# A change to a kernel

A Trainium2 kernel in raw Bass. Each change is traced through the code before it is run; then its result is given, and at the end why.

## The inputs

From the reference program:

~~~python
D_MODEL = 1024
BATCH = 1
SEQ = 128
DEPTH = 2
DEC_BATCH = 1
DEC_SEQ = 2048
PAST_LEN = 128
GRID_W = 64
D_MIX = D_MODEL
BRANCH_W = D_MIX // 4
Q_BLOCK = 128
ROPE_THETA = 10000.0
EPS = 1e-6
MLA_V = 64
MLA_HEADS = BRANCH_W // MLA_V
MLA_NOPE = 64
MLA_ROPE = 32
MLA_QK = MLA_NOPE + MLA_ROPE
MLA_Q_RANK = 192
MLA_KV_RANK = 128
MLA_W = MLA_HEADS * MLA_V
SSD_P = 64
SSD_HEADS = BRANCH_W // SSD_P
SSD_W = SSD_HEADS * SSD_P
SSD_GROUPS = 2
SSD_N = 64
SSD_CONV = 3
SSD_CHUNK = 128
SSD_CONV_CH = SSD_W + 2 * SSD_GROUPS * SSD_N
CF_W = BRANCH_W
CF_K = 31
GQA_HD = 64
GQA_HEADS = BRANCH_W // GQA_HD
GQA_KV_HEADS = 2
GQA_W = GQA_HEADS * GQA_HD
SPLITS = (MLA_Q_RANK, MLA_KV_RANK, MLA_ROPE, MLA_W,
          SSD_CONV_CH, 2 * SSD_HEADS, SSD_W,
          CF_W, CF_W, CF_W,
          GQA_W, GQA_KV_HEADS * GQA_HD, GQA_KV_HEADS * GQA_HD, GQA_W)
IN_W = sum(SPLITS)
kernel_name = 'hybrid_diffusion_mla_ssd_conformer_gqa'
~~~

The reference program's inputs, by name, type and shape:

~~~text
x_prompt: float32 [1, 128, 1024]
x_sample: float32 [1, 2048, 1024]
cache_mla_ckv: float32 [1, 2, 128, 128]
cache_mla_krope: float32 [1, 2, 128, 32]
cache_gqa_k: float32 [1, 2, 128, 2, 64]
cache_gqa_v: float32 [1, 2, 128, 2, 64]
state_ssd: float32 [1, 2, 2, 4, 64, 64]
c: float32 [1, 1024]
c_ctx: float32 [1024]
w_mod: float32 [2, 1024, 3072]
b_mod: float32 [2, 3072]
norm_g: float32 [2, 1024]
w_in: float32 [2, 1024, 2920]
w_out: float32 [2, 1024, 1024]
mla_q_norm_g: float32 [2, 192]
mla_w_uq: float32 [2, 192, 384]
mla_kv_norm_g: float32 [2, 128]
mla_w_ukv: float32 [2, 128, 512]
mla_q_head_g: float32 [2, 96]
mla_k_head_g: float32 [2, 96]
ssd_conv_w: float32 [2, 3, 512]
ssd_conv_b: float32 [2, 512]
ssd_dt_bias: float32 [2, 2, 4]
ssd_a_log: float32 [2, 2, 4]
ssd_d: float32 [2, 4]
ssd_norm_g: float32 [2, 256]
cf_conv_w: float32 [2, 31, 256]
cf_conv_b: float32 [2, 256]
cf_ln_g: float32 [2, 256]
cf_ln_b: float32 [2, 256]
gqa_q_g: float32 [2, 64]
gqa_k_g: float32 [2, 64]
~~~

## The kernel

This version passes the check below. Parts that the changes do not touch are left out, as marked.

~~~python
from contextlib import ExitStack
import numpy as np
import concourse.bass as bass
from concourse import mybir
F32 = mybir.dt.float32
F32R = mybir.dt.float32r
I32 = mybir.dt.int32
ALU = mybir.AluOpType
ACT = mybir.ActivationFunctionType
AX = mybir.AxisListType
P = 128
D = 1024
DC = D // P
DEPTH = 2
LAT = 2048
NLAT = LAT // P
NT = NLAT + 1
CTX = NT - 1
# ... lines 19 to 26 left out
IN_W = 2920
QR, KVR, ROPE, NOPE, QK, HD = 192, 128, 32, 64, 96, 64
# ... lines 29 to 34 left out
        row = np.repeat(np.arange(LAT // GRID_W), GRID_W).astype(np.float32)
# ... lines 36 to 46 left out
START = 1
class Chain:
    def __init__(self, eng, sem, per=0, n=0):
        self.eng, self.sem, self.base, self.per, self.k = eng, sem, n * per if per else 0, per, 0
# ... lines 51 to 54 left out
    def go(self, ins):
        self.k += 1
        ins.then_inc(self.sem, 1)
    def tile(self, n):
        assert self.k in (0, self.per), (self.sem, self.k)
        self.base, self.k = n * self.per, 0
    def end(self):
        assert self.k in (0, self.per), (self.sem, self.k)
class Lagged(Chain):
    def __call__(self, ins):
        self.k += 1
        ins.then_inc(self.sem, 1)
        if self.k > 1:
            self.eng.wait_ge(self.sem, self.base + self.k - 1 + START)
    def settle(self):
        self.eng.wait_ge(self.sem, self.base + self.k + START)
def emit(ins, sem, eng, value):
    ins.then_inc(sem, 1)
    eng.wait_ge(sem, value + START)
def rsqrt_steps(dve, step, y, v, t):
    step(dve.tensor_scalar(y.bitcast(I32), v.bitcast(I32), -0.5, 1597463007.0, ALU.mult, ALU.add))
    for _ in range(3):
        step(dve.scalar_tensor_tensor(t, y, -0.5, y, ALU.mult, ALU.mult))
# ... lines 78 to 83 stand in the diff
    def sb(self, name, shape, dt=F32):
        return self.x.enter_context(self.nc.sbuf_tensor(f"{self.tag}_{name}", shape, dt))
    def ps(self, name, shape):
        return self.x.enter_context(self.nc.psum_tensor(f"{self.tag}_{name}", shape, F32))
# ... lines 88 to 98 stand in the diff
        s = Scope(nc, x, "const")
        made, stored = s.sem("made"), s.sem("stored")
        zeros = s.sb("zeros", [32, 2304])
        block = s.block()
# ... lines 103 to 118 left out
        def _(sp):
            sp.wait_ge(made, 11 + START)
            for h in range(4, NH):
# ... lines 122 to 198 stand in the diff
def rope_steps(pool, step, t1, t2, src, cos, sin):
    h = src.shape[1]
    def over_heads(tab):
        return tab.unsqueeze(1).broadcast_to([P, h, tab.shape[-1]])
    step(pool.tensor_tensor(t1, src, over_heads(cos), ALU.mult))
    q = src.shape[-1] // 4
    for b in range(2):
# ... lines 206 to 216 stand in the diff
        gkv = s.sb("gkv", [P, KVR])
# ... lines 218 to 224 stand in the diff
        junk = s.sb("junk", [P, D])
        pss, pv, pr, ptmp = (s.sb(n, [P, 1]) for n in ("pss", "pv", "pr", "ptmp"))
# ... lines 227 to 253 left out
        XY = s.sb("XY", [P, 4, P + 2 * hx])
# ... lines 255 to 260 left out
        fb = s.sb("fb", [P, 2])
        QST = s.sb("QST", [QK, 4, P])
# ... lines 263 to 269 stand in the diff
                 "st_dt st_v3 st_v st_q st_k st_g st_gd st_xc st_yc st_out act_steps act_pre dve_steps dve_pre "
                 "taps padded hist_ready xy_ready xh_ready xc_ready conv_ready conv_steps act_hist "
                 "pool_steps").split()
        q = {n: s.sem(n) for n in names}
        block = s.block()
        @block.sync
        def _(sp):
# ... lines 277 to 283 left out
            with nc.allow_non_contiguous_dma(reason="broadcast gains"):
                sp.dma_start(wuq[:, :, :], A["mla_w_uq"][l].rearrange("(a p) n -> p a n", a=2)).then_inc(q["small"], 16)
                sp.dma_start(wukv[:, :], A["mla_w_ukv"][l]).then_inc(q["small"], 16)
                sp.dma_start(gq[:, :], A["mla_q_norm_g"][l].partition_broadcast(P)).then_inc(q["small"], 16)
                sp.dma_start(gkv[:, :], A["mla_kv_norm_g"][l].partition_broadcast(P)).then_inc(q["small"], 16)
                for h in range(8):
                    g = A["mla_q_head_g" if h < 4 else "mla_k_head_g"]
                    sp.dma_start(qkg[:, h, :], g[l].partition_broadcast(P)).then_inc(q["small"], 16)
                for h in range(6):
                    g = A["gqa_q_g" if h < 4 else "gqa_k_g"]
                    sp.dma_start(gg[:, h, :], g[l].partition_broadcast(P)).then_inc(q["small"], 16)
            def load_x(m, par):
                if not (isinstance(m, int) and m == 0):
                    sp.wait_ge(q["xn_ready"], m + START)
# ... lines 298 to 308 stand in the diff
                sp.dma_start(cb[:, :], A["ssd_conv_b"][l].rearrange("(f p) -> p f", p=P)).then_inc(q["taps"], 16)
                for f in range(2):
                    sp.dma_start(fw[:, f, :], A["cf_conv_w"][l][:, f * P:(f + 1) * P].rearrange("k p -> p k")).then_inc(q["taps"], 16)
                sp.dma_start(fb[:, :], A["cf_conv_b"][l].rearrange("(f p) -> p f", p=P)).then_inc(q["taps"], 16)
            def store_conv(m, at, width, par):
                sp.wait_ge(q["xc_ready"], m + 1 + START)
                sp.dma_start(S.XC[:, :, bass.ds(at, P + 2 * hx * width)].rearrange("f p t -> p f t"),
# ... lines 316 to 319 left out
            def tile(n, par, last, conv=True):
# ... lines 321 to 323 left out
                sp.dma_start(S.DT[bass.ds(n * P, P), :], E0[:, 352:360]).then_inc(q["st_dt"], 16)
# ... lines 325 to 337 left out
                sp.dma_start(S.G[bass.ds(n * P, P), :], GT[:, :]).then_inc(q["st_gd"], 16)
                if not last:
                    sp.wait_ge(q["qkr_ready"], n + 1 + START)
                    sp.dma_start(rp[:, :], A["rope"][bass.ds((n + 1) * P, P), :]).then_inc(q["rp_loaded"], 16)
# ... lines 342 to 345 left out
            for n, per in (("st_dt", 16), ("st_v3", 32), ("st_v", 16), ("st_q", 16), ("st_k", 16), ("st_g", 96),
                           ("st_gd", 16), ("st_xc", 16), ("st_yc", 16)):
                sp.wait_ge(q[n], per * NT + START)
            sp.wait_ge(q["st_out"], 64 + START)
        @block.scalar
        def _(act):
            step = Chain(act, q["act_steps"], 7)
            def pre(m, par):
                act.wait_ge(q["x_loaded"], (m + 1) * 16 + START)
                emit(act.activation(junk[:, :], xt[par][:, :], ACT.Square, accum_out=pss[:, :]), q["ss_ready"], act, m + 1)
                act.wait_ge(q["r_ready"], m + 1 + START)
# ... lines 357 to 368 stand in the diff
                        emit(ins, q["ht_act"], act, m + 1)
            def tile(n, par, last, conv=True):
# ... lines 371 to 373 left out
                step(act.activation(E0[:, :], b[2][:, 0:360], ACT.Copy))
# ... lines 375 to 425 left out
                for o in range(2):
                    rows = slice(o * HD, (o + 1) * HD)
# ... lines 428 to 450 left out
        def _(dve):
# ... lines 452 to 462 left out
            def conv_x(m, par, width=0):
# ... lines 464 to 469 left out
                for k in (0, 2):
                    for f in range(4):
# ... lines 472 to 474 left out
                        ins = dve.scalar_tensor_tensor(XY[:, f, 0:w_], X[:, f, k:k + w_], cw[:, f, k:k + 1], XY[:, f, 0:w_],
# ... lines 476 to 486 left out
            def conv_g(m, par, taps, width=0):
                X, w_ = TW if width else GW[par], P + 2 * hg * width
                for k in taps:
                    for f in range(2):
# ... lines 491 to 497 left out
                        ins = dve.scalar_tensor_tensor(y, X[:, f, k:k + w_], fw[:, f, k:k + 1], y, ALU.mult, ALU.add)
                        if final:
                            emit(ins, q["conv_ready"], dve, m + 1)
                        else:
                            conv(ins)
            def pre(m, par):
                pst = Chain(dve, q["dve_pre"], RSQRT + 3, m)
                dve.wait_ge(q["ss_ready"], m + 1 + START)
                pst(dve.tensor_scalar(pv[:, :], pss[:, :], 1.0 / D, EPS, ALU.mult, ALU.add))
                rsqrt_steps(dve, lambda i: pst(i) if pst.k < RSQRT else emit(i, q["r_ready"], dve, m + 1),
# ... lines 508 to 520 stand in the diff
                        emit(ins, q["ht_dve"], dve, m + 1)
                pst.end()
            def tile(n, par, last, with_conv=True):
# ... lines 524 to 560 left out
                def rows(a, b_, w_):
# ... lines 562 to 614 left out
        def _(pe):
# ... lines 616 to 622 left out
            def tokens(par, bank, parts):
                at = 0
# ... lines 625 to 636 left out
            def tile(n, par, last):
# ... lines 638 to 649 left out
                pe.transpose(b[7][:, 2 * P:3 * P], ck[:, :], K.ident[:, :]).then_inc(q["s1_done"], 1)
                pe.wait_ge(q["gates_ready"], n + START)
                tokens(par, 4, [(C_G, D_Q), (D_G, IN_W)]).then_inc(q["t2_done"], 1)
# ... lines 653 to 667 left out
                for pair in range(3):
                    mm = pe.transpose(b[5][:, pair * P:(pair + 1) * P],
                                      GR[:, 2 * pair:2 * pair + 2, :].rearrange("p h d -> p (h d)"), K.ident[:, :])
                mm.then_inc(q["s5_done"], 1)
# ... lines 672 to 678 stand in the diff
            tile(CTX, 0, True)
def cache_phase(nc, A, K, S, l):
    with ExitStack() as x:
        s = Scope(nc, x, f"cache{l}")
# ... lines 683 to 697 left out
        pt, pkv, pk, pgk = (s.ps(n, [P, 512]) for n in ("pt", "pkv", "pk", "pgk"))
        loaded, turned, copied, kv_done, sq_ready, kn_ready, kt_done, st_ready, stored, ach, dch = (
            s.sem(n) for n in ("loaded", "turned", "copied", "kv_done", "sq_ready", "kn_ready", "kt_done",
                               "st_ready", "stored", "act_steps", "dve_steps"))
        block = s.block()
# ... lines 703 to 722 left out
        def _(pe):
            pe.wait_ge(loaded, 96 + START)
            pe.transpose(pt[:, 0:P], ck[:, :], K.ident[:, :]).then_inc(turned, 1)
            pe.wait_ge(copied, 1 + START)
            pe.matmul(pkv[:, :], ckT[:, :], wukv[:, :], start=True, stop=True).then_inc(kv_done, 1)
            for h in range(2):
                pe.transpose(pgk[0:HD, h * P:(h + 1) * P], gk[:, h, :], K.ident[:, :])
            pe.wait_ge(kn_ready, 1 + START)
            for h in range(4):
                mm = pe.transpose(pk[0:QK, h * P:(h + 1) * P], KN[:, h, :], K.ident[:, :])
            mm.then_inc(kt_done, 1)
# ... lines 734 to 773 left out
def _scan_prepare(nc, A, K, S, l, dt, dA, Sb, Sp, init):
    with ExitStack() as x:
        s = Scope(nc, x, f"prep{l}")
        n8 = [P, NT, 8]
        bias = s.sb("bias", [P, 8])
# ... lines 779 to 781 left out
        pt = s.ps("pt", [P, 512])
        loaded, zeroed, s_loaded, t_ready, u_ready, ln_ready, turned, dch = (
            s.sem(n) for n in ("loaded", "zeroed", "s_loaded", "t_ready", "u_ready", "ln_ready", "turned", "dve_steps"))
        block = s.block()
        @block.sync
        def _(sp):
            with nc.allow_non_contiguous_dma(reason="narrow rows"):
                sp.dma_start(dt[:, :, :], S.DT.rearrange("(n p) c -> p n c", p=P)).then_inc(loaded, 16)
                sp.dma_start(bias[:, :], A["ssd_dt_bias"][l].rearrange("d h -> (d h)").partition_broadcast(P)).then_inc(loaded, 16)
                sp.dma_start(al[:, :], A["ssd_a_log"][l].rearrange("d h -> (d h)").partition_broadcast(P)).then_inc(loaded, 16)
                sp.wait_ge(zeroed, 1 + START)
                for dr in range(2):
                    for grp in range(2):
                        sp.dma_start(si[:, dr, grp, grp * HD:(grp + 1) * HD],
                                     A["state_ssd"][0, l, dr, 2 * grp:2 * grp + 2].rearrange("h p n -> (h p) n")).then_inc(s_loaded, 16)
        @block.gpsimd
        def _(pool):
            for i in range(2):
                pool.memset(Sb[i][:, :], 0.0)
                pool.memset(Sp[i][:, :], 0.0)
            pool.memset(si[:, :, :, :], 0.0).then_inc(zeroed, 1)
        @block.tensor
        def _(pe):
            pe.wait_ge(s_loaded, 64 + START)
            for i in range(4):
                mm = pe.transpose(pt[:, i * P:(i + 1) * P], si[:, i // 2, i % 2, :], K.ident[:, :])
            mm.then_inc(turned, 1)
        @block.scalar
        def _(act):
            act.wait_ge(t_ready, 1 + START)
            act.activation(t[:, :, :], t[:, :, :], ACT.Exp)
            act.activation(al[:, :], al[:, :], ACT.Exp).then_inc(u_ready, 1)
            act.wait_ge(t_ready, 2 + START)
            act.activation(g[:, :, :], u[:, :, :], ACT.Ln).then_inc(ln_ready, 1)
        @block.vector
        def _(dve):
            step = Chain(dve, dch)
            dve.wait_ge(loaded, 48 + START)
# ... lines 820 to 832 left out
            step(dve.scalar_tensor_tensor(dA[:, :, :], dt[:, :, :], -1.0, al[:, :].unsqueeze(1).broadcast_to(n8),
# ... lines 834 to 841 stand in the diff
    def v(ap, g):
        return ap[g * HD:(g + 1) * HD, 2 * g * HD:(2 * g + 2) * HD].rearrange("p (h d) -> p h d", h=2)
    for g, order in ((0, step.go), (1, step)):
        dec = decay[g * HD:(g + 1) * HD, 2 * g:2 * g + 2].unsqueeze(2).broadcast_to([HD, 2, HD])
# ... lines 846 to 848 left out
def _scan_backward(nc, A, K, S, l, dt, dA, Sb, Sc, init):
    W4 = 4 * HD
    AFTER, BEFORE, UPTO, FROM = range(4)
    with ExitStack() as x:
        s = Scope(nc, x, f"back{l}")
        X = [s.sb(f"X{i}", [P, 3, P]) for i in range(2)]
# ... lines 855 to 858 left out
        pt = [s.ps(f"pt{i}", [P, 512]) for i in range(2)]
        ps = [s.ps(f"ps{i}", [P, 512]) for i in range(2)]
        x_loaded = [s.sem(f"x_loaded{i}") for i in range(2)]
        stored = [s.sem(f"stored{i}") for i in range(2)]
        turned, xt_ready, xw_ready, st_done, s_ready, dch, uch, ach, first = (
            s.sem(n) for n in ("turned", "xt_ready", "xw_ready", "st_done", "s_ready", "dve_steps", "update_steps",
                               "act_steps", "first"))
        block = s.block()
# ... lines 867 to 875 left out
        def _(sp):
            def load(n, par):
                sp.dma_start(X[par][:, :, :], S.XC[0:3, :, bass.ds(conv_at(n, 1), P)].rearrange("f p t -> p f t")).then_inc(x_loaded[par], 16)
            load(CTX, 0)
            def body(k, par, cnt, n, kind):
                if kind == 0:
                    load(NLAT - 1, 1)
                else:
                    sp.wait_ge(s_ready, k + START)
                    sp.dma_start(S.SB[bass.ds(n, 1), :, :].rearrange("n p c -> p (n c)"), Sb[par][:, :]).then_inc(stored[par], 16)
# ... lines 886 to 911 left out
            def body(k, par, cnt, n, n_next, cnt_next):
                if n_next is not None:
                    turn(k + 1, 1 - par, n_next, cnt_next, not is_ctx(n))
                pe.wait_ge(xw_ready, k + 1 + START)
                pe.matmul(ps[par][:, 0:W4], XT[par][:, 2 * P:3 * P], xw[par][:, :, :].rearrange("p h d -> p (h d)"),
                          start=True, stop=True).then_inc(st_done, 1)
# ... lines 918 to 920 left out
        def _(act):
            step = Chain(act, ach, 1)
            def body(k, par, cnt, n, n_next, cnt_next):
                step.tile(k)
                act.wait_ge(turned, k + 1 + START)
                if not is_ctx(n):
                    act.wait_ge(s_ready, k - 1 + START)
                step(act.activation(ex[par][:, :], pt[par][:, 384:392], ACT.Exp))
                emit(act.activation(XT[par][:, :], pt[par][:, 0:384], ACT.Copy), xt_ready, act, k + 1)
            walk(act, body)
# ... lines 931 to 954 left out
def _scan_forward(nc, A, K, S, l, dt, dA, Sp, Sc, init):
    W4 = 4 * HD
    AFTER, BEFORE, UPTO, FROM = range(4)
    with ExitStack() as x:
        s = Scope(nc, x, f"fwd{l}")
        X = [s.sb(f"X{i}", [P, 4, P]) for i in range(2)]
# ... lines 961 to 967 left out
        G = s.sb("G", [P, 2, 2, P])
# ... lines 969 to 977 left out
        pA, pG0, pG1, pF, pR, pY, pO, pT = (s.ps(n, [P, 512]) for n in ("pA", "pG0", "pG1", "pF", "pR", "pY", "pO", "pT"))
        small = s.sem("small")
        loaded = [s.sem(f"loaded{i}") for i in range(2)]
        stored = [s.sem(f"stored{i}") for i in range(2)]
# ... lines 982 to 984 left out
        block = s.block()
# ... lines 986 to 1004 left out
            def load(n, par, ctx=False):
                sp.dma_start(X[par][:, :, :], S.XC[:, :, bass.ds(conv_at(n, 1), P)].rearrange("f p t -> p f t")).then_inc(loaded[par], 16)
                sp.dma_start(Z[par][:, :], S.G[bass.ds(n * P, P), 256:512]).then_inc(loaded[par], 16)
                if not ctx:
                    sp.dma_start(Sp[par][:, W4:2 * W4], S.SB[bass.ds(n, 1), :, :].rearrange("n p c -> p (n c)")).then_inc(loaded[par], 16)
# ... lines 1010 to 1109 left out
        def _(pool):
            def body(k, par, n, cnt_next, cnt):
                pool.wait_ge(q["dts_ready"], k + 1 + START)
                pool.wait_ge(q["seg_done"], k + START)
                for dr, tri in ((0, UPTO), (1, FROM)):
                    emit(pool.tensor_tensor(R[:, dr, :, :], K.tri[:, tri, :].unsqueeze(1).broadcast_to([P, 4, P]),
                                            per_head(dAs[par][:, 4 * dr:4 * dr + 4], P), ALU.mult),
                         q["R_ready"], pool, 2 * k + 1 + dr)
                pool.wait_ge(q["xt_ready"], k + 1 + START)
                pool.wait_ge(q["y_ready"], k + START)
                emit(pool.tensor_tensor(xd[:, :, :], h4(XT[par][:, 0:W4]), per_head(dsk[:, :]), ALU.mult),
                     q["xd_ready"], pool, k + 1)
            pool.wait_ge(small, 16 + START)
            walk(pool, body)
# ... lines 1124 to 1175 left out
def attention_phase(nc, A, K, S, l):
# ... lines 1177 to 1179 left out
    NB = 4
    BODY = 2 * NB
# ... lines 1182 to 1189 left out
    with ExitStack() as x:
# ... lines 1191 to 1206 left out
        p1 = [s.ps(f"p1{i}", [P, 512]) for i in range(2)]
# ... lines 1208 to 1214 left out
        block = s.block()
# ... lines 1216 to 1220 left out
        def _(sp):
            def body(j, final):
                for hb in range(2):
                    for b in range(NB):
                        i = NB * hb + b
                        sp.wait_ge(q["o_ready"], j * BODY + i + 1 + START)
                        sp.dma_start(S.O[b * 512:(b + 1) * 512, bass.ds((j * 2 + hb) * HD, HD)].rearrange("(t p) d -> p t d", p=P),
                                     Ost[b % 2][:, :, :]).then_inc(q[f"stored{b % 2}"], 16)
            walk(sp, body)
            for i in range(2):
                sp.wait_ge(q[f"stored{i}"], 16 * NH * NB // 2 + START)
# ... lines 1232 to 1369 left out
            def load(h, par):
                act.dma_start(kraw[:, :], S.KT[bass.ds(h, 1), :, 0:KEYS].rearrange("h r t -> r (h t)")).then_inc(q["k_loaded"], 16)
                act.dma_start(qraw[:, :], S.QT[bass.ds(h, 1), :, 0:LAT].rearrange("h r t -> r (h t)")).then_inc(q["q_loaded"], 16)
                act.dma_start(V[par][:, :, :], S.V[bass.ds(h, 1), :, 0:NKT, :].rearrange("h p s d -> p (h s d)")).then_inc(q[f"v_loaded{par}"], 16)
# ... lines 1374 to 1411 left out
        def _(dve):
# ... lines 1413 to 1441 left out
            def add(B, i, p):
                sums, pair = acc[i % 2], Pb[p % 3]
                dve.wait_ge(q["exp_done"], B * NPAIR + p + 1 + START)
                if p == 0:
# ... lines 1446 to 1448 left out
                    ins = dve.tensor_tensor(sums[:, :], pair[:, 0:512], pair[:, 512:1024], ALU.add)
                else:
# ... lines 1451 to 1455 left out
                    ins = dve.tensor_tensor(sums[:, :], sums[:, :], pair[:, 0:512], ALU.add)
                emit(ins, q["acc_done"], dve, B * ND + DP.index(p) + 1)
            def body(j, final):
                for i in range(BODY):
                    B = j * BODY + i
                    last = final and i == BODY - 1
# ... lines 1462 to 1483 left out
def context_attention_phase(nc, A, K, S, l):
    with ExitStack() as x:
# ... lines 1486 to 1490 left out
        sums = s.sb("sums", [P, NH])
# ... lines 1492 to 1496 left out
        loaded, s_done, mx_ready, e_ready, t_done, t_ready, pv_done, r_ready, o_ready, stored = (
            s.sem(n) for n in ("loaded", "s_done", "mx_ready", "e_ready", "t_done", "t_ready", "pv_done", "r_ready",
                               "o_ready", "stored"))
        block = s.block()
        @block.sync
        def _(sp):
            sp.dma_start(Q[:, :, :], S.QT[:, :, CTX * P:].rearrange("h r t -> r h t")).then_inc(loaded, 16)
            sp.dma_start(Kt[:, :, :], S.KT[:, :, (CTX + 1) * P:].rearrange("h r t -> r h t")).then_inc(loaded, 16)
            sp.dma_start(V[:, :, :], S.V[:, :, CTX + 1, :].rearrange("h p d -> p h d")).then_inc(loaded, 16)
            sp.wait_ge(o_ready, 1 + START)
            sp.dma_start(S.O[CTX * P:, 0:NH * HD], O[:, :, :].rearrange("p h d -> p (h d)")).then_inc(stored, 16)
            sp.wait_ge(stored, 16 + START)
# ... lines 1509 to 1523 left out
        def _(act):
            act.wait_ge(mx_ready, 1 + START)
            for h in range(NH):
                act.activation(Pr[:, h, :], pS[:, h * P:(h + 1) * P], ACT.Exp, bias=mx[:, h:h + 1],
                               accum_out=sums[:, h:h + 1]).then_inc(e_ready, 1)
            act.wait_ge(t_done, 1 + START)
            act.activation(PT[:, :, :], pT[:, :], ACT.Copy).then_inc(t_ready, 1)
        @block.vector
        def _(dve):
            dve.wait_ge(s_done, 1 + START)
            dve.tensor_reduce(mx[:, :], pS[:, :].rearrange("p (h k) -> p h k", k=P), AX.X, ALU.max, negate=True).then_inc(mx_ready, 1)
            dve.wait_ge(e_ready, NH + START)
            dve.reciprocal(sums[:, :], sums[:, :]).then_inc(r_ready, 1)
            dve.wait_ge(r_ready, 1 + START)
# ... lines 1538 to 1544 stand in the diff
        O = [s.sb(f"O{i}", [P, 768]) for i in range(2)]
        C = [s.sb(f"C{i}", [P, 2, P]) for i in range(2)]
        cst = s.sb("cst", [P, 6])
        mv = s.sb("mv", [P, 2])
        md = s.sb("md", [P, 1])
        vv, rr, tt = (s.sb(n, [P, 2]) for n in ("vv", "rr", "tt"))
        ct, cth, c1, sq = (s.sb(n, [P, 256]) for n in ("ct", "cth", "c1", "sq"))
        ng, lg, lb = (s.sb(n, [P, 256]) for n in ("ng", "lg", "lb"))
        G = [s.sb(f"G{i}", [P, D]) for i in range(2)]
        X = [s.sb(f"X{i}", [P, D]) for i in range(2)]
# ... lines 1555 to 1559 left out
        pY = [s.ps(f"pY{i}", [P, D]) for i in range(2)]
        w_loaded = s.sem("w_loaded")
        loaded = [s.sem(f"loaded{i}") for i in range(2)]
        x_loaded = [s.sem(f"x_loaded{i}") for i in range(2)]
        stored = [s.sem(f"stored{i}") for i in range(2)]
        og_ready, t_done, ot_ready, y_done, y_ready, dch, tch, gains, halved, ct_done, sq_ready, c_ready, cth_ready = (
            s.sem(n) for n in ("og_ready", "t_done", "ot_ready", "y_done", "y_ready", "dve_steps", "scaled", "gains",
                               "halved", "ct_done", "sq_ready", "c_ready", "cth_ready"))
        block = s.block()
# ... lines 1569 to 1574 left out
        def _(sp):
            def load(n, par):
                rows = bass.ds(n * P, P)
                sp.dma_start(C[par][:, :, :], S.YC[:, :, bass.ds(conv_at(n, KW // 2), P)].rearrange("f p t -> p f t")).then_inc(loaded[par], 16)
                sp.dma_start(O[par][:, :], S.O[rows, :]).then_inc(loaded[par], 16)
                sp.dma_start(G[par][:, :], S.G[rows, :]).then_inc(loaded[par], 16)
            def load_x(n, par):
                sp.dma_start(X[par][:, :], xin[bass.ds(n * P, P), :]).then_inc(x_loaded[par], 16)
# ... lines 1583 to 1585 left out
            with nc.allow_non_contiguous_dma(reason="broadcast gains"):
                for t_, src in ((ng, "ssd_norm_g"), (lg, "cf_ln_g"), (lb, "cf_ln_b")):
                    sp.dma_start(t_[:, :], A[src][l].partition_broadcast(P)).then_inc(gains, 16)
            for c in range(DC):
                sp.dma_start(w[:, c, :], A["w_out"][l, c * P:(c + 1) * P, :]).then_inc(w_loaded, 16)
            def body(n, par, load_b, load_xt):
                if load_b:
                    sp.wait_ge(og_ready, n + 1 + START)
                    load(n + 2, par)
                if load_xt:
                    sp.wait_ge(y_ready, n + START)
# ... lines 1597 to 1605 stand in the diff
            sp.wait_ge(stored[0], 16 * (NT + 1) // 2 + START)
            sp.wait_ge(stored[1], 16 * NLAT // 2 + START)
        @block.tensor
        def _(pe):
            def turn_conv(n, par, cnt):
                pe.wait_ge(loaded[par], cnt * 48 + 48 + START)
                pe.wait_ge(ot_ready, (0 if isinstance(n, int) and n < 2 else n - 1) + START)
# ... lines 1613 to 1620 left out
            def body(n, par, cnt, turn_next=True, conv_next=True):
                pe.wait_ge(ot_ready, n + 1 + START)
                pe.wait_ge(tch, (0 if isinstance(n, int) and n < 2 else n - 1) + START)
                for half in range(2):
                    cols = slice(half * 512, (half + 1) * 512)
# ... lines 1626 to 1645 left out
        def _(act):
            def square(n, par, cnt):
                act.wait_ge(loaded[par], cnt * 48 + 48 + START)
                emit(act.activation(sq[:, :], O[par][:, 512:768], ACT.Square, accum_out=vv[:, 0:1]), sq_ready, act, n + 1)
                act.wait_ge(c_ready, n + 1 + START)
                emit(act.activation(cth[:, :], ct[:, :], ACT.Tanh), cth_ready, act, n + 1)
            square(0, 0, 0)
            def body(n, par, j, last):
                act.wait_ge(t_done, n + 1 + START)
                act.wait_ge(y_done, n + START)
                act.activation(oT[par][:, :, :], pT[par][:, :], ACT.Copy).then_inc(ot_ready, 1)
                if not last:
                    square(n + 1, 1 - par, j + par)
            walk(act, body)
        @block.vector
        def _(dve):
# ... lines 1662 to 1666 left out
            def gates(n, par, cnt):
# ... lines 1668 to 1671 left out
                halves_ = cst[:, :].rearrange("p (o c) -> p o c", o=2)
# ... lines 1673 to 1684 left out
                dve.wait_ge(loaded[par], cnt * 48 + 48 + START)
# ... lines 1686 to 1693 left out
            gates(0, 0, 0)
            def body(n, par, j, last):
# ... lines 1696 to 1702 stand in the diff
            walk(dve, body)
INPUTS = {
    "x": (NT * P, D), "cache_mla_ckv": (1, DEPTH, P, KVR), "cache_mla_krope": (1, DEPTH, P, ROPE),
    "cache_gqa_k": (1, DEPTH, P, 2, HD), "cache_gqa_v": (1, DEPTH, P, 2, HD),
    "state_ssd": (1, DEPTH, 2, 4, HD, HD), "c": (1, D), "c_ctx": (D,), "w_mod": (DEPTH, D, 3 * D),
    "b_mod": (DEPTH, 3 * D), "norm_g": (DEPTH, D), "w_in": (DEPTH, D, IN_W), "w_out": (DEPTH, D, D),
# ... lines 1709 to 1715 left out
OUTPUTS = {
    "y": (NT * P, D), "new_mla_ckv": (1, DEPTH, P, KVR), "new_mla_krope": (1, DEPTH, P, ROPE),
    "new_gqa_k": (1, DEPTH, P, 2, HD), "new_gqa_v": (1, DEPTH, P, 2, HD),
    "new_state_ssd": (1, DEPTH, 2, 4, HD, HD),
}
class Scratch:
# ... lines 1722 to 1729 stand in the diff
        self.G = dram("G", NT * P, D)
        self.DT = dram("DT", NT * P, 8)
        self.XC = dram("XC", 4, P, NT * P + 2)
        self.YC = dram("YC", 2, P, NT * P + 2 * (KW // 2))
        self.SB = dram("SB", NT, P, 256)
        self.O = dram("O", NT * P, 768)
        self.X1 = dram("X1", NT * P, D)
class Persistent:
    def __init__(self, nc, x):
        def sb(name, shape):
            return x.enter_context(nc.sbuf_tensor(name, shape, F32))
        self.ident = sb("ident", [P, P])
# ... lines 1742 to 1759 stand in the diff
                scan_phase(nc, A, K, S, l)
# ... lines 1761 to 1768 stand in the diff
    arrays = {n: np.asarray(inputs[n]) for n in INPUTS if n not in ("x", "rope")}
    arrays["x"] = np.concatenate([np.asarray(inputs["x_sample"])[0], np.asarray(inputs["x_prompt"])[0]], 0)
    arrays["rope"] = rope_table()
    nc = bacc.Bacc("TRN2", target_bir_lowering=False, num_devices=1)
    A, feeds = {}, {}
    for n, shape in INPUTS.items():
        A[n] = nc.dram_tensor(f"in_{n}", shape, F32, kind="ExternalInput").ap()
        feeds[f"in_{n}"] = np.ascontiguousarray(arrays[n])
    for n, shape in OUTPUTS.items():
        A[n] = nc.dram_tensor(f"out_{n}", shape, F32, kind="ExternalOutput").ap()
# ... lines 1779 to 1782 left out
~~~

## The check

Each version is built for the chip and then run in the instruction-level simulator with its race detector on. The run must end, and the outputs must be finite and agree with the reference within bounds. A version can fail by a data race, a semaphore race, a deadlock, NaN or inf, wrong values, a read of memory that it has not written, or a refusal by the build. The simulator fills memory that was never written with NaN and refuses most reads of bytes that still belong to an earlier tile.

## Change 1, to the kernel above

~~~diff
--- before.py
+++ after.py
@@ -78,6 +78,8 @@
         step(dve.tensor_tensor(t, t, v, ALU.mult))
         step(dve.scalar_tensor_tensor(y, t, 1.5, y, ALU.add, ALU.mult))
 RSQRT = 10
+def is_ctx(n):
+    return isinstance(n, int) and n == CTX
 class Scope:
     def __init__(self, nc, x, tag):
         self.nc, self.x, self.tag, self.sems = nc, x, tag, []
@@ -88,11 +90,13 @@
     def sem(self, name):
         self.sems.append(self.x.enter_context(self.nc.semaphore(f"{self.tag}_{name}")))
         return self.sems[-1]
-    def block(self):
+    def start(self):
         for sem in self.sems:
             self.nc.gpsimd.sem_clear(sem)
             self.nc.gpsimd.sem_inc(sem, START)
         self.nc.all_engine_barrier()
+    def block(self):
+        self.start()
         return self.x.enter_context(self.nc.Block())
 def constants_phase(nc, K, S):
     with ExitStack() as x:
@@ -122,77 +126,108 @@
                 sp.dma_start(S.QT[h, HD:QK, :], zeros[:, 0:NT * P]).then_inc(stored, 16)
                 sp.dma_start(S.KT[h, HD:QK, :], zeros[:, 0:NSLOT * P]).then_inc(stored, 16)
             sp.wait_ge(stored, 16 * 8 + START)
-def modulation_phase(nc, A, K, S, l):
+def modulation_phase(nc, A, K, S, w_in, w_in_loaded):
+    RING, NB = 4, 6
     with ExitStack() as x:
-        s = Scope(nc, x, f"mod{l}")
-        w = s.sb("w", [P, DC, 3 * D])
+        s = Scope(nc, x, "mod")
+        w = [s.sb(f"w{i}", [P, 3 * D]) for i in range(RING)]
         cc = s.sb("cc", [P, 2, DC])
         th = s.sb("th", [P, 2, DC])
         sc = s.sb("sc", [P, 2, DC])
-        scb = s.sb("scb", [P, 2, DC, P])
-        bm = s.sb("bm", [P, 2 * DC])
-        ng = s.sb("ng", [P, DC])
-        gb = s.sb("gb", [P, D])
-        out = s.sb("out", [P, 2, 2 * DC])
-        pm = s.ps("pm", [P, 2 * DC, 2])
-        pg = [s.ps(f"pg{i}", [P, 512]) for i in range(4)]
-        small, wl, tanhed, silued, mods, gates, dch, kept, stored = (
-            s.sem(n) for n in ("small", "wl", "tanhed", "silued", "mods", "gates", "dch", "kept", "stored"))
+        bias = s.sb("bias", [HD + 2, DEPTH, NB // 2, 512])
+        rows = s.sb("rows", [HD + 2, DEPTH, NB // 2, 512])
+        ng = s.sb("ng", [P, DEPTH, DC])
+        sel = s.sb("sel", [HD + 2, 2, P])
+        pm = [[s.ps(f"pm{l}{i}", [P, 512]) for i in range(NB // 2)] for l in range(DEPTH)]
+        pt = s.ps("pt", [P, 2 * DC, 2])
+        pg = s.ps("pg", [P, 512])
+        small, cond, tanhed, silued, rowed, turned, kept, spread, gated, dch = (
+            s.sem(n) for n in ("small", "cond", "tanhed", "silued", "rowed", "turned", "kept", "spread", "gated", "dch"))
+        loaded = [s.sem(f"loaded{i}") for i in range(RING)]
+        used = s.sem("used")
         block = s.block()
+        halves_ = [(HD * h, HD * h + 2) for h in range(2)]
+        def turned_at(l, h):
+            return pt if h == 0 else pm[l][0][:, 0:4 * DC].rearrange("p (m k) -> p m k", k=2)
         @block.sync
         def _(sp):
+            def load(i):
+                sp.dma_start(w[i % RING][:, :], A["w_mod"][i // DC, (i % DC) * P:(i % DC + 1) * P, :]).then_inc(loaded[i % RING], 16)
             with nc.allow_non_contiguous_dma(reason="small vectors, channels on partitions"):
-                sp.dma_start(cc[:, 0, :], A["c"][0].rearrange("(c p) -> p c", p=P)).then_inc(small, 16)
-                sp.dma_start(cc[:, 1, :], A["c_ctx"].rearrange("(c p) -> p c", p=P)).then_inc(small, 16)
-                sp.dma_start(bm[:, :], A["b_mod"][l, 0:2 * D].rearrange("(c p) -> p c", p=P)).then_inc(small, 16)
-                sp.dma_start(ng[:, :], A["norm_g"][l].rearrange("(c p) -> p c", p=P)).then_inc(small, 16)
-                sp.dma_start(gb[:, :], A["b_mod"][l, 2 * D:3 * D].partition_broadcast(P)).then_inc(small, 16)
-                for c in range(DC):
-                    sp.dma_start(w[:, c, :], A["w_mod"][l, c * P:(c + 1) * P, :]).then_inc(wl, 16)
-                sp.wait_ge(kept, 1 + START)
-                for n in range(NT):
-                    sp.dma_start(S.MOD[n], out[:, 1 if n == CTX else 0, :]).then_inc(stored, 16)
-                sp.wait_ge(stored, 16 * NT + START)
+                sp.dma_start(cc[:, 0, :], A["c"][0].rearrange("(c p) -> p c", p=P)).then_inc(cond, 16)
+                sp.dma_start(cc[:, 1, :], A["c_ctx"].rearrange("(c p) -> p c", p=P)).then_inc(cond, 16)
+                for i in range(RING):
+                    load(i)
+                for l in range(DEPTH):
+                    sp.dma_start(ng[:, l, :], A["norm_g"][l].rearrange("(c p) -> p c", p=P)).then_inc(small, 16)
+                    for h, (p0, p1) in enumerate(halves_):
+                        src = A["b_mod"][l].rearrange("(i h n) -> i h n", h=2, n=512)[:, h, :]
+                        sp.dma_start(bias[p0:p1, l, :, :], src.partition_broadcast(2)).then_inc(small, 16)
+            for i in range(RING, DEPTH * DC):
+                sp.wait_ge(used, i - RING + 1 + START)
+                load(i)
+            for c in range(DC):
+                sp.dma_start(w_in[:, c, :], A["w_in"][0, c * P:(c + 1) * P, :]).then_inc(w_in_loaded, 16)
+        @block.tensor
+        def _(pe):
+            pe.wait_ge(silued, 1 + START)
+            for i in range(DEPTH * DC):
+                l, c = divmod(i, DC)
+                pe.wait_ge(loaded[i % RING], 16 * (i // RING + 1) + START)
+                for blk in range(NB):
+                    p0, p1 = halves_[blk % 2]
+                    mm = pe.matmul(pm[l][blk // 2][p0:p1, :], sc[:, :, c], w[i % RING][:, 512 * blk:512 * (blk + 1)],
+                                   start=(c == 0), stop=(c == DC - 1))
+                mm.then_inc(used, 1)
+            for l in range(DEPTH):
+                pe.wait_ge(rowed, l + 1 + START)
+                if l:
+                    pe.wait_ge(kept, l + START)
+                for m in range(2 * DC):
+                    blk, at = divmod(m * P, 512)
+                    p0, p1 = halves_[blk % 2]
+                    mm = pe.matmul(turned_at(l, blk % 2)[:, m, :], rows[p0:p1, l, blk // 2, at:at + P], K.ident[p0:p1, p0:p1], start=True, stop=True)
+                mm.then_inc(turned, 1)
+                for k in range(2):
+                    for h, (p0, p1) in enumerate(halves_):
+                        pe.wait_ge(gated, 4 * l + 2 * k + h + START)
+                        pe.matmul(pg[:, :], sel[p0:p1, k, :], rows[p0:p1, l, 2, :], start=True, stop=True).then_inc(spread, 1)
         @block.scalar
         def _(act):
-            act.wait_ge(small, 80 + START)
+            act.wait_ge(cond, 32 + START)
             act.activation(th[:, :, :], cc[:, :, :], ACT.Tanh, scale=0.5).then_inc(tanhed, 1)
+            for i in range(4 * DEPTH):
+                act.wait_ge(spread, i + 1 + START)
+                l, k, h = i // 4, i // 2 % 2, i % 2
+                act.activation(K.gate[:, 2 * l + k, 512 * h:512 * (h + 1)], pg[:, :], ACT.Copy).then_inc(gated, 1)
         @block.vector
         def _(dve):
             step = Chain(dve, dch)
             dve.wait_ge(tanhed, 1 + START)
             step(dve.scalar_tensor_tensor(sc[:, :, :], th[:, :, :], 1.0, cc[:, :, :], ALU.add, ALU.mult))
-            step(dve.tensor_scalar(sc[:, :, :], sc[:, :, :], 0.5, None, ALU.mult))
-            for k in range(2):
-                ins = dve.tensor_copy(scb[:, k, :, :], sc[:, k, :].unsqueeze(2).broadcast_to([P, DC, P]))
-                emit(ins, silued, dve, k + 1)
-            dve.wait_ge(mods, 1 + START)
-            for k in range(2):
-                step(dve.tensor_tensor(out[:, k, DC:2 * DC], pm[:, 0:DC, k], bm[:, 0:DC], ALU.add))
-                step(dve.tensor_tensor(out[:, k, 0:DC], pm[:, DC:2 * DC, k], bm[:, DC:2 * DC], ALU.add))
-                step(dve.scalar_tensor_tensor(out[:, k, 0:DC], out[:, k, 0:DC], 1.0, ng[:, :], ALU.add, ALU.mult))
-            dve.wait_ge(gates, 1 + START)
-            for k in range(2):
-                for j in range(2):
-                    cols = slice(512 * j, 512 * (j + 1))
-                    step(dve.tensor_tensor(K.gate[:, k, cols], pg[2 * k + j][:, :], gb[:, cols], ALU.add))
-            dve.nop().then_inc(kept, 1)
-        @block.tensor
-        def _(pe):
-            pe.wait_ge(silued, 2 + START)
-            pe.wait_ge(wl, 16 * DC + START)
-            for m in range(2 * DC):
-                for c in range(DC):
-                    mm = pe.matmul(pm[:, m, :], w[:, c, m * P:(m + 1) * P], sc[:, :, c],
-                                   start=(c == 0), stop=(c == DC - 1))
-            mm.then_inc(mods, 1)
-            for k in range(2):
-                for j in range(2):
-                    for c in range(DC):
-                        mm = pe.matmul(pg[2 * k + j][:, :], scb[:, k, c, :],
-                                       w[:, c, 2 * D + 512 * j:2 * D + 512 * (j + 1)],
-                                       start=(c == 0), stop=(c == DC - 1))
-            mm.then_inc(gates, 1)
+            emit(dve.tensor_scalar(sc[:, :, :], sc[:, :, :], 0.5, None, ALU.mult), silued, dve, 1)
+            for p0, p1 in halves_:
+                step(dve.tensor_copy(sel[p0:p1, :, :], K.ident[p0:p1, p0:p1].unsqueeze(2).broadcast_to([2, 2, P])))
+            dve.wait_ge(small, 16 * 3 * DEPTH + START)
+            for l in range(DEPTH):
+                dve.wait_ge(used, DC * (l + 1) + START)
+                for p0, p1 in halves_:
+                    for i in range(NB // 2):
+                        ins = dve.tensor_tensor(rows[p0:p1, l, i, :], pm[l][i][p0:p1, :], bias[p0:p1, l, i, :], ALU.add)
+                        if i < NB // 2 - 1 or p0 == 0:
+                            step(ins)
+                emit(ins, rowed, dve, l + 1)
+            for l in range(DEPTH):
+                dve.wait_ge(turned, l + 1 + START)
+                for k in range(2):
+                    for h in range(2):
+                        c, src = slice(4 * h, 4 * h + 4), turned_at(l, h)
+                        step(dve.tensor_copy(K.mod[:, l, k, DC + 4 * h:DC + 4 * h + 4], src[:, c, k]))
+                        ins = dve.scalar_tensor_tensor(K.mod[:, l, k, c], src[:, DC + 4 * h:DC + 4 * h + 4, k], 1.0, ng[:, l, c],
+                                                       ALU.add, ALU.mult)
+                        if not (k and h):
+                            step(ins)
+                emit(ins, kept, dve, l + 1)
 def halves(ap, b):
     q = ap.shape[-1] // 4
     return ap.rearrange("p h (a b q) -> p h a b q", a=2, b=2, q=q)[:, :, :, b, :]
@@ -206,11 +241,15 @@
         sb = sin.rearrange("p (a b q) -> p a b q", a=2, b=2, q=q)[:, :, b, :]
         step(pool.tensor_tensor(halves(t2, b), halves(src, 1 - b), sb.unsqueeze(1).broadcast_to([P, h, 2, q]),
                                 ALU.mult))
-def projection_phase(nc, A, K, S, l, xin):
+def input_weights(nc, x, l):
+    s = Scope(nc, x, f"w_in{l}")
+    w, loaded = s.sb("w", [P, DC, IN_W]), s.sem("loaded")
+    s.start()
+    return w, loaded
+def projection_phase(nc, A, K, S, l, xin, w, w_loaded):
     hx, hg = 1, KW // 2
     with ExitStack() as x:
         s = Scope(nc, x, f"proj{l}")
-        w = s.sb("w", [P, DC, IN_W])
         wuq = s.sb("wuq", [QK, 2, 4 * QK])
         wukv = s.sb("wukv", [P, 4 * P])
         gq = s.sb("gq", [P, QR])
@@ -218,7 +257,6 @@
         qkg = s.sb("qkg", [P, 8, QK])
         gg = s.sb("gg", [P, 6, HD])
         xt = [s.sb(f"xt{i}", [P, D]) for i in range(2)]
-        md = [s.sb(f"md{i}", [P, 2 * DC]) for i in range(2)]
         rp = s.sb("rp", [P, RT])
         xn = s.sb("xn", [P, D])
         hT = [s.sb(f"hT{i}", [P, DC, P]) for i in range(2)]
@@ -263,7 +301,7 @@
         KST = s.sb("KST", [QK, 4, P])
         GST = s.sb("GST", [P, 3, P])
         b = [s.ps(f"b{i}", [P, 512]) for i in range(8)]
-        names = ("w_loaded small x_loaded md_loaded rp_loaded gains ss_ready r_ready xn_ready xT_done ht_act ht_dve "
+        names = ("small x_loaded rp_loaded gains ss_ready r_ready xn_ready xT_done ht_act ht_dve "
                  "t0_done t1_done t2_done t3_done s1_done s2_done s3_done s5_done f0_done f1_done e0_ready e3_ready "
                  "th1_ready th2_ready th3_ready qlck_ready lt_ready sq_ready qk_ready qkr_ready gn_ready gr_ready "
                  "gate1_ready gates_ready fb_ready fg_ready qst_ready kst_ready gst_ready "
@@ -298,11 +336,8 @@
                     sp.wait_ge(q["ht_act"], m + START)
                     sp.wait_ge(q["ht_dve"], m + START)
                 sp.dma_start(xt[par][:, :], xin[bass.ds(m * P, P), :]).then_inc(q["x_loaded"], 16)
-                sp.dma_start(md[par][:, :], S.MODR[bass.ds(m * P, P), :]).then_inc(q["md_loaded"], 16)
             load_x(0, 0)
             sp.dma_start(rp[:, :], A["rope"][0:P, :]).then_inc(q["rp_loaded"], 16)
-            for c in range(DC):
-                sp.dma_start(w[:, c, :], A["w_in"][l, c * P:(c + 1) * P, :]).then_inc(q["w_loaded"], 16)
             with nc.allow_non_contiguous_dma(reason="taps, channels on partitions"):
                 for f in range(4):
                     sp.dma_start(cw[:, f, :], A["ssd_conv_w"][l][:, f * P:(f + 1) * P].rearrange("k p -> p k")).then_inc(q["taps"], 16)
@@ -357,12 +392,12 @@
                 act.wait_ge(q["xT_done"], m + START)
                 emit(act.activation(xn[:, :], xt[par][:, :], ACT.Copy, scale=pr[:, :]), q["xn_ready"], act, m + 1)
             def evac_hT(m, par):
+                md = K.mod[:, l, 1 if is_ctx(m) else 0, :]
                 act.wait_ge(q["xT_done"], m + 1 + START)
-                act.wait_ge(q["md_loaded"], (m + 1) * 16 + START)
                 pst = Chain(act, q["act_pre"], 3, m)
                 for c in range(4):
                     ins = act.activation(hT[par][:, c, :], b[0][:, c * P:(c + 1) * P], ACT.Identity,
-                                         scale=md[par][:, c:c + 1], bias=md[par][:, DC + c:DC + c + 1])
+                                         scale=md[:, c:c + 1], bias=md[:, DC + c:DC + c + 1])
                     if c < 3:
                         pst(ins)
                     else:
@@ -508,13 +543,13 @@
                             pr[:, :], pv[:, :], ptmp[:, :])
                 assert pst.k == RSQRT
             def evac_hT(m, par):
+                md = K.mod[:, l, 1 if is_ctx(m) else 0, :]
                 pst = Chain(dve, q["dve_pre"], RSQRT + 3, m)
                 pst.k = RSQRT
                 dve.wait_ge(q["xT_done"], m + 1 + START)
-                dve.wait_ge(q["md_loaded"], (m + 1) * 16 + START)
                 for c in range(4, 8):
                     ins = dve.tensor_scalar(hT[par][:, c, :], b[1][:, (c - 4) * P:(c - 3) * P],
-                                            md[par][:, c:c + 1], md[par][:, DC + c:DC + c + 1], ALU.mult, ALU.add)
+                                            md[:, c:c + 1], md[:, DC + c:DC + c + 1], ALU.mult, ALU.add)
                     if c < 7:
                         pst(ins)
                     else:
@@ -672,7 +707,7 @@
             pe.wait_ge(q["xn_ready"], 1 + START)
             xT(0)
             pe.wait_ge(q["small"], 16 * 18 + START)
-            pe.wait_ge(q["w_loaded"], 16 * DC + START)
+            pe.wait_ge(w_loaded, 16 * DC + START)
             with pe.Fori(0, NLAT // 2) as j:
                 for u in range(2):
                     tile(j * 2 + u, u, False)
@@ -834,8 +869,6 @@
                                           ALU.mult, ALU.mult))
             dve.wait_ge(turned, 1 + START)
             step(dve.tensor_copy(init[:, :, :], pt[:, :]))
-def is_ctx(n):
-    return isinstance(n, int) and n == CTX
 def conv_at(n, half):
     return LAT + 2 * half if is_ctx(n) else n * P + half
 def state_update(dve, step, last, new, old, decay, made):
@@ -1538,7 +1571,7 @@
             dve.wait_ge(pv_done, 1 + START)
             dve.tensor_tensor(O[:, :, :], pO[:, :].rearrange("p (h d) -> p h d", d=HD),
                               sums[:, :].unsqueeze(2).broadcast_to([P, NH, HD]), ALU.mult).then_inc(o_ready, 1)
-def output_phase(nc, A, K, S, l, xin, xout):
+def output_phase(nc, A, K, S, l, xin, xout, w_in=None, w_in_loaded=None):
     with ExitStack() as x:
         s = Scope(nc, x, f"out{l}")
         w = s.sb("w", [P, DC, D])
@@ -1597,9 +1630,14 @@
                     load_x(n + 1, 1 - par)
                 sp.wait_ge(y_ready, n + 1 + START)
                 sp.dma_start(xout[bass.ds(n * P, P), :], Y[par][:, :]).then_inc(stored[par], 16)
-            with sp.Fori(0, NLAT // 2 - 1) as j:
+            body(0, 0, True, True)
+            body(1, 1, True, True)
+            if w_in is not None:
+                for c in range(DC):
+                    sp.dma_start(w_in[:, c, :], A["w_in"][l + 1, c * P:(c + 1) * P, :]).then_inc(w_in_loaded, 16)
+            with sp.Fori(0, NLAT // 2 - 2) as j:
                 for u in range(2):
-                    body(j * 2 + u, u, True, True)
+                    body(j * 2 + (u + 2), u, True, True)
             body(NLAT - 2, 0, True, True)
             body(NLAT - 1, 1, False, True)
             body(CTX, 0, False, False)
@@ -1696,7 +1734,7 @@
                 if not last:
                     gates(n + 1, 1 - par, j + par)
                 dve.wait_ge(y_done, n + 1 + START)
-                emit(dve.tensor_tensor(t[:, :], pY[par][:, :], K.gate[:, 1 if last else 0, :], ALU.mult), tch, dve, n + 1)
+                emit(dve.tensor_tensor(t[:, :], pY[par][:, :], K.gate[:, 2 * l + (1 if last else 0), :], ALU.mult), tch, dve, n + 1)
                 dve.wait_ge(x_loaded[par], j * 16 + 16 + START)
                 dve.wait_ge(stored[par], j * 16 + START)
                 emit(dve.tensor_tensor(Y[par][:, :], X[par][:, :], t[:, :], ALU.add), y_ready, dve, n + 1)
@@ -1722,8 +1760,6 @@
     def __init__(self, nc, kind):
         def dram(name, *shape):
             return nc.dram_tensor(f"scratch_{name}", shape, F32, kind=kind).ap()
-        self.MODR = dram("MODR", NT * P, 2 * DC)
-        self.MOD = self.MODR.rearrange("(n p) c -> n p c", p=P)
         self.QT = dram("QT", NH, QK, NT * P)
         self.KT = dram("KT", NH, QK, NSLOT * P)
         self.V = dram("V", NH, P, NSLOT, HD)
@@ -1742,18 +1778,22 @@
         self.ident2 = sb("ident2", [P, HD])
         self.ones = sb("ones", [P, P])
         self.tri = sb("tri", [P, 4, P])
-        self.gate = sb("gate", [P, 2, D])
+        self.mod = sb("mod", [P, DEPTH, 2, 2 * DC])
+        self.gate = sb("gate", [P, 2 * DEPTH, D])
 def build(nc, A, phases="pksao", kind="Internal", layers=DEPTH):
     S = Scratch(nc, kind)
     with ExitStack() as x:
         K = Persistent(nc, x)
         constants_phase(nc, K, S)
+        weights = ExitStack()
         for l in range(layers):
             xin = A["x"] if l == 0 else S.X1
             xout = A["y"] if l == DEPTH - 1 else S.X1
-            modulation_phase(nc, A, K, S, l)
-            if "p" in phases:
-                projection_phase(nc, A, K, S, l, xin)
+            if l == 0:
+                w_in, w_in_loaded = input_weights(nc, weights, l)
+                modulation_phase(nc, A, K, S, w_in, w_in_loaded)
+            projection_phase(nc, A, K, S, l, xin, w_in, w_in_loaded)
+            weights.close()
             if "k" in phases:
                 cache_phase(nc, A, K, S, l)
             if "s" in phases:
@@ -1761,8 +1801,12 @@
             if "a" in phases:
                 attention_phase(nc, A, K, S, l)
                 context_attention_phase(nc, A, K, S, l)
-            if "o" in phases:
+            if l + 1 < layers:
+                w_in, w_in_loaded = input_weights(nc, weights, l + 1)
+                output_phase(nc, A, K, S, l, xin, xout, w_in, w_in_loaded)
+            else:
                 output_phase(nc, A, K, S, l, xin, xout)
+        weights.close()
 def kernel(**inputs):
     import concourse.bacc as bacc
     from concourse.bass_utils import run_bass_kernel_spmd
~~~

### Trace

1. Hunks in order.
   - `is_ctx` moves up; `Scope.start` is split from `block`.
   - `modulation_phase` is rewritten: ring `w` of 4, `bias`, `rows`, `sel`, six `pm` banks, `pt`, `pg`, new semaphores; it also loads `w_in`.
   - `input_weights` is new; projection loses `w`, `md`, `w_loaded`, `md_loaded` and the MODR load.
   - Both `evac_hT` read `K.mod`; PE waits `w_loaded`.
   - `output_phase` peels two store bodies and prefetches `w_in` of layer l+1; the gate index becomes `2 * l + ...`.
   - Scratch drops MODR and MOD; `K.mod` is new and `K.gate` doubles; `build` manages the `weights` stack.

2. Ring of `w`. `load(i)` for i=4 waits `used` 1, which follows trip 0's six matmuls. i=15 waits `used` 12, so trip 11, the previous user of slot 3, is done. PE at i=0 waits `loaded[0]` 16; i=7 waits `loaded[3]` 32; i=15 waits `loaded[3]` 64. Can two loads share a slot's semaphore in flight? No: the second is issued only after PE consumed the first. `cond` is waited at its full 32, and `small` at 96 = 6 DMAs × 16.

3. Accumulation. `pm[l][blk // 2][p0:p1, :]` puts block 0 on partitions 0–1 and block 1 on 64–65 of one bank. Does `start=(c == 0)` of the second clear the first's bits? The Trainium skill's PSUM page says that the zero region is the bank times the written 32-partition quadrants; quadrants 0 and 2 differ, so both sums survive. Each output is 512 fp32, one bank. Banks are 6 + `pt` + `pg` = 8; the old `pm`, equally small as `pt`, stood before four full banks.

4. Rows. DVE waits `used` 8 for l=0 while PE moves on to `pm[1]`, which is another set of banks. The add takes PSUM `pm` and SBUF `bias` at the same start partition: one PSUM input, legal. For p0=0 all three go through `step`; for p0=64, i=0 and 1 do, and i=2 goes through `emit(ins, rowed, ...)`. `bias` is filled at exactly those partitions, index 2i+h matching `"(i h n)"`.

5. Turning rows into columns. m=0..3 gives blk 0 (h=0), 4..7 blk 1 (h=1), 8..11 blk 2 (h=0), 12..15 blk 3 (h=1). The two halves come from row tiles 0 and 64. Can they meet in one bank? `turned_at` sends h=0 to `pt` and h=1 to `pm[l][0]`, so row tiles are kept in separate banks. `pm[l][0]` was read before `rowed`. For l=1 PE waits `kept` 1, after DVE finished reading `pt`. DVE reads `c` = 0:4 and 8:12 from h=0, 4:8 and 12:16 from h=1, matching. Shift goes to `DC..`, `(1+scale)*g` to `0..DC`, as the removed code had it.

6. Gates. i = 4l+2k+h. PE waits `gated` i, writes `pg`, increments `spread`; ACT waits i+1, copies and increments `gated`. First: 0 then 1; middle i=4 (l=1): 4 then 5; last: 7 then 8. Different row tiles do use `pg`, but a full round trip separates them. `sel` row p, slot k is `ident[p, k]` spread over 128, so the matmul picks row k; `sel` precedes `rowed`. `K.gate[:, 2l+k]` matches the new read. Nobody waits for `gated` 8: is the last gate write visible in the output phase? ACT is strict FIFO, and many later ACT results are waited on by DVE before that read, so it is ordered.

7. Condition operand. `sc[:, :, c]` is [128, 2] stationary, giving row 0 = c and row 1 = c_ctx. `silued` is now 1, and PE waits 1.

8. `weights` lifetime. The stack is entered before the modulation scope and closed after projection's scope, so nesting is last-in-first-out. After `close` the stack takes layer 1's tensor before the output scope opens. `start` clears and raises the new semaphore, then a barrier follows; the eight DMAs come later. PE waits 128 + START before the token matmuls. The layer 0 semaphore was met in full before it is released.

9. Output store loop. `body(0)`, `body(1)`, then `Fori(0, 6)` with `j * 2 + (u + 2)` = 2..13, then 14, 15, 16: the same 17 tiles and parities. The prefetch touches only `w_in`, which no output instruction reads.

10. Space. `w_in` is 8×2920×4 = 93,440 B. Output-phase printed tensors give about 68 KB, and the left-out ones cannot be summed exactly. Modulation: 93,440 + 49,152 + 12,288 + 12,288 and small ones, plus about 20 KB persistent, lies well below 208 KiB. Projection grows by 8,192 B net; its total cannot be formed from the printed lines.

11. Choice of modulation row in projection. `md = K.mod[:, l, 1 if is_ctx(m) else 0, :]` depends on a Python integer, where MODR was addressed by a run-time `m`. If ACT or DVE called `evac_hT(n + 1, ...)` in a loop trip with n = 15 as an expression, `is_ctx` would be False and tile 16 would get row 0. PE's printed loop does run n=0..15 as expressions, but PE does not select `md`. The ACT and DVE `tile` calls and loops are left out. Their `conv` and `with_conv` arguments suggest peeled tiles, where m could be the integer 16. Nothing printed shows a wrong row.

12. Removed waits. `md_loaded` went with its buffer. `K.mod` is finished before `kept`, each write waited by DVE itself, and later phases start behind a barrier. ACT's scale and bias are [P, 1] SBUF slices, which are legal.

13. Forecast. All printed counts, banks and row tiles agree. The riskiest new access is the turn matmuls from two row tiles, closed by `return pt if h == 0 else pm[l][0]...`. The remaining exposure is the unprinted callers of `evac_hT`, which would show as wrong values. A pass is the likelier result.

Verdict before the run: it passes the check (chance of passing: 69 in 100).

### Result

The version passed the check.

## Why change 1 passed

A near version failed with a data race:

~~~text
PsumBankConflict: PSUM bank conflict (core 0): PE WRITE(mod_pt) and the earlier PE WRITE(mod_pt) both use PSUM bank 6, partitions 0-31, and nothing orders them: the earlier instruction is PE instruction #100 and engine PE is only synchronized with PE instructions through #72. PSUM collision: two Tensor Engine matmuls from different row tiles (stationary operands at SBUF partitions 0 and 64, tiling mode 32x128) write the same PSUM bank quadrant (partitions 0-127 and 0-127) without ordering. The PE array runs different row tiles of one tiling mode concurrently; on trn2 this is NRT error 1004 (PSUM_COLLISION) at 4 or more fp32 columns per matmul and silently wrong sums at 1-2 columns.
[cut]
~~~

From that version to this one:

~~~diff
--- before.py
+++ after.py
@@ -148,4 +148,6 @@
         block = s.block()
         halves_ = [(HD * h, HD * h + 2) for h in range(2)]
+        def turned_at(l, h):
+            return pt if h == 0 else pm[l][0][:, 0:4 * DC].rearrange("p (m k) -> p m k", k=2)
         @block.sync
         def _(sp):
@@ -185,5 +187,5 @@
                     blk, at = divmod(m * P, 512)
                     p0, p1 = halves_[blk % 2]
-                    mm = pe.matmul(pt[:, m, :], rows[p0:p1, l, blk // 2, at:at + P], K.ident[p0:p1, p0:p1], start=True, stop=True)
+                    mm = pe.matmul(turned_at(l, blk % 2)[:, m, :], rows[p0:p1, l, blk // 2, at:at + P], K.ident[p0:p1, p0:p1], start=True, stop=True)
                 mm.then_inc(turned, 1)
                 for k in range(2):
@@ -219,8 +221,11 @@
                 dve.wait_ge(turned, l + 1 + START)
                 for k in range(2):
-                    step(dve.tensor_copy(K.mod[:, l, k, DC:2 * DC], pt[:, 0:DC, k]))
-                    ins = dve.scalar_tensor_tensor(K.mod[:, l, k, 0:DC], pt[:, DC:2 * DC, k], 1.0, ng[:, l, :], ALU.add, ALU.mult)
-                    if k == 0:
-                        step(ins)
+                    for h in range(2):
+                        c, src = slice(4 * h, 4 * h + 4), turned_at(l, h)
+                        step(dve.tensor_copy(K.mod[:, l, k, DC + 4 * h:DC + 4 * h + 4], src[:, c, k]))
+                        ins = dve.scalar_tensor_tensor(K.mod[:, l, k, c], src[:, DC + 4 * h:DC + 4 * h + 4, k], 1.0, ng[:, l, c],
+                                                       ALU.add, ALU.mult)
+                        if not (k and h):
+                            step(ins)
                 emit(ins, kept, dve, l + 1)
 def halves(ap, b):
~~~

The riskiest place is the turn of `rows` into columns. Operands for `blk % 2 == 0` start at partition 0, those for `blk % 2 == 1` at partition 64, so these K=2 matmuls sit in two row tiles, and each writes all 128 partitions of its output. PE queue order does not separate them: the PSUM page says different row tiles may not access one bank at the same time, and software must order them.

`return pt if h == 0 else pm[l][0]...` keeps the two row tiles in separate banks. `pm[l][0]` is free by then, because PE waits `rowed`, which follows DVE's reads of that bank.

The near version wrote `pt[:, m, :]` for every m. Its message names PE #100 as the earlier of two PE writes to `mod_pt`, stationary operands at partitions 0 and 64, PE synchronized only through #72. The likely pair straddles the change of half at m=3 to m=4: counting 96 accumulation matmuls, four turn matmuls precede the first at partition 64.

The gate matmuls also alternate row tiles in `pg`, but each waits `gated`, which follows ACT's copy of the preceding result.

On a chip. No chip run of this version is shown, and a pass in the simulator leaves that open.

The trace in hindsight. The forecast was right, and step 5 decided it: it asked whether the two row tiles meet in one bank and closed that with `turned_at`. Step 6 closed the same hazard for `pg` by the round trip through `gated`. Recounted: 16 ring loads, `small` 96, `gated` waits 0 to 7, store tiles 2 to 13 in the loop. Step 10 has two false figures, neither of which touches the verdict: the output tensors whose declarations are printed sum to about 64.5 KB, not 68 KB, and projection grows by 8,320 B net (`gate` 8,192 and `mod` 256, less `md` 128), not 8,192 B. Step 8's claim that the layer 0 semaphore "was met in full" agrees with the printed wait of 16 × 8. Step 10's projection total and step 11's callers of `evac_hT` rested on left-out lines; the pass settles both for this build and simulator run. Step 6's ordering of the last gate write leaned partly on left-out later waits; the race detector reported nothing there.

To carry over. When matmuls of one tiling mode take operands from different partition bases with small K, check that each row tile writes its own PSUM bank quadrant, or that a wait (such as a semaphore round trip) or an explicit drain separates them; TensorE queue order alone does not.
